# A change to a kernel

A Trainium2 kernel in Tile for eight cores. Each change is traced through the code before it is run; then its result is given, and at the end why.

## The inputs

From the reference program:

~~~python
D_MODEL = 1024
BATCH = 1
SEQ = 1024
DEPTH = 1
CHUNK = 64
N_META = 16
Q_BLOCK = 128
HEAD_DIM = 64
N_HEADS_FOX = 8
N_HEADS_SB = 8
WIDTH_FOX = N_HEADS_FOX * HEAD_DIM
WIDTH_SB = N_HEADS_SB * HEAD_DIM
D_FF = 2816
CONV_WIDTH = 3
EPS = 1e-6
SPLIT_SIZES = (WIDTH_FOX, WIDTH_FOX, WIDTH_FOX, N_HEADS_FOX,
               WIDTH_SB, WIDTH_SB, WIDTH_SB, D_MODEL, D_MODEL)
PROJ_WIDTH = sum(SPLIT_SIZES)
SPLIT_POINTS = tuple(sum(SPLIT_SIZES[:i + 1]) for i in range(len(SPLIT_SIZES) - 1))
kernel_name = "hybrid_fox_stickbreak_convffn_block"
_drawn_inputs = setup_float32
def setup_float32(seed: int = 0) -> dict:
    key = jax.random.key(0)
    ks = jax.random.split(key, 13)
    x = jax.random.normal(ks[0], (BATCH, SEQ, D_MODEL), jnp.float32)
    meta_tokens = jax.random.normal(ks[1], (N_META, D_MODEL), jnp.float32)
    norm_gains = 1.0 + 0.05 * jax.random.normal(ks[2], (DEPTH, 4, D_MODEL), jnp.float32)
    w_in = jax.random.normal(ks[3], (DEPTH, D_MODEL, PROJ_WIDTH), jnp.float32) * D_MODEL ** -0.5
    b_forget = jax.random.uniform(ks[4], (DEPTH, N_HEADS_FOX), jnp.float32, minval=1.0, maxval=6.0)
    w_o_fox = jax.random.normal(ks[5], (DEPTH, WIDTH_FOX, D_MODEL), jnp.float32) * WIDTH_FOX ** -0.5
    w_o_sb = jax.random.normal(ks[6], (DEPTH, WIDTH_SB, D_MODEL), jnp.float32) * WIDTH_SB ** -0.5
    w_out = jax.random.normal(ks[7], (DEPTH, D_MODEL, D_MODEL), jnp.float32) * D_MODEL ** -0.5
    w_up = jax.random.normal(ks[8], (DEPTH, D_MODEL, 2 * D_FF), jnp.float32) * D_MODEL ** -0.5
    conv_w = jax.random.normal(ks[9], (DEPTH, CONV_WIDTH, 2 * D_FF), jnp.float32) * CONV_WIDTH ** -0.5
    conv_b = 0.02 * jax.random.normal(ks[10], (DEPTH, 2 * D_FF), jnp.float32)
    w_down = jax.random.normal(ks[11], (DEPTH, D_FF, D_MODEL), jnp.float32) * D_FF ** -0.5
    return {"x": x, "meta_tokens": meta_tokens, "norm_gains": norm_gains, "w_in": w_in,
            "b_forget": b_forget, "w_o_fox": w_o_fox, "w_o_sb": w_o_sb, "w_out": w_out,
            "w_up": w_up, "conv_w": conv_w, "conv_b": conv_b, "w_down": w_down}
def setup_float32(seed=0):
    import zlib
    import numpy as np
    out = dict(_drawn_inputs(seed))
    spreads = {}
    factors = {'conv_b': 3.51}
    for name, (base, spread) in spreads.items():
        noise = np.random.default_rng([zlib.crc32(name.encode()), seed]).standard_normal(out[name].shape)
        drawn = base * np.exp(spread * noise) if base else spread * noise
        out[name] = __import__('jax').numpy.asarray(drawn.astype(out[name].dtype))
    for name, factor in factors.items():
        out[name] = (out[name] * factor).astype(out[name].dtype)
    return out
def setup_inputs():
    return {k: jnp.asarray(v).astype(jnp.bfloat16) for k, v in setup_float32(0).items()}
~~~

## The kernel

This version passes the check below.

~~~python
from contextlib import ExitStack
import concourse.bass as bass
import concourse.tile as tile
from concourse import mybir
from concourse.libnrt import ArmIdentity, PhysicalAddress, get_dma_mask_from_physical
from concourse.replica_groups import logical_to_physical_core_id
FP32 = mybir.dt.float32
BF16 = mybir.dt.bfloat16
ACT = mybir.ActivationFunctionType
ALU = mybir.AluOpType
AX = mybir.AxisListType
P = 128
L = 1040
LP = 1152
NT = 9
NMETA = 16
D = 1024
KD = 8
FF = 2816
NF = 22
EPS = 1e-6
OWN = 130
OFF_QA, OFF_KA, OFF_VA, OFF_F = 0, 512, 1024, 1536
OFF_QB, OFF_KB, OFF_VB, OFF_GA = 1544, 2056, 2568, 3080
GROUPS = [list(range(8))]
QG = [(0, 384), (384, 768), (768, 1040)]
def input_shard_spec():
    return {}
def kernel(tc, ins, outs):
    nc = tc.nc
    x = ins["x"]
    meta = ins["meta_tokens"]
    w_in = ins["w_in"]
    out = outs[0]
    pid_sp = nc.sync.partition_id()
    pid_dve = nc.vector.partition_id()
    ET = mybir.EngineType
    with tc.sbuf_pool(name="sb", bufs=1) as sb, tc.psum_pool(name="psc", bufs=4) as psc, \
            tc.psum_pool(name="pmx", bufs=2) as pmx, tc.psum_pool(name="pob", bufs=2) as pob, \
            tc.tile_pool(name="dr", bufs=1, space=bass.MemoryType.DRAM) as dr, ExitStack() as es:
        es.enter_context(tc.manual_schedule(engines={ET.Activation, ET.Pool, ET.SP, ET.PE, ET.DVE}))
        def at(offset, shape, dtype, name):
            return sb.tile(shape, dtype, name=name, offset=offset)
        def nbytes(shape, dtype):
            n = 4 if dtype == FP32 else 2
            for s in shape[1:]:
                n *= s
            return (n + 31) // 32 * 32
        class Region:
            def __init__(self, start, end):
                self.p, self.end = start, end
            def tile(self, shape, dtype, name):
                o = self.p
                self.p += nbytes(shape, dtype)
                assert self.p <= self.end, (name, self.p, self.end)
                return sb.tile(shape, dtype, name=name, offset=o)
        def bank(pool=psc, dtype=FP32):
            n = 512 if dtype == FP32 else 1024
            return pool.tile([P, n], dtype, name="bank", tag="bank")
        C = Region(0, 12288)
        RA = Region(12288, 45056)
        RX = Region(45056, 77824)
        RD = Region(77824, 139264)
        RT = Region(139264, 167936)
        RE = Region(167936, 210752)
        nc.scalar.preload_act_table_set("natural_log_exp_and_others")
        ident = C.tile([P, P], BF16, "ident")
        triu = C.tile([P, P], FP32, "triu")
        onesf = C.tile([P, P], FP32, "onesf")
        tri = C.tile([P, P], BF16, "tri")
        neg1 = C.tile([P, P], BF16, "neg1")
        cmask = C.tile([P, P], BF16, "cmask")
        onesd = C.tile([P, P], BF16, "onesd")
        oR = C.tile([P, 8, OWN], BF16, "oR")
        g3bc = C.tile([P, D], BF16, "g3bc")
        gT = C.tile([P, 32], FP32, "gT")
        cw = C.tile([P, 4 * 44], FP32, "cw")
        cwb = C.tile([P, 2, 48], BF16, "cwb")
        gTb = C.tile([P, 32], BF16, "gTb")
        bfc = C.tile([P, 1], BF16, "bfc")
        nbf = C.tile([P, 1], FP32, "nbf")
        oA2A = C.tile([P, 8, OWN], BF16, "oA2A")
        epsT = C.tile([P, 1], FP32, "epsT")
        wqV = RE.tile([P, KD, 129], BF16, "wqV")
        wqQ = RE.tile([P, KD, 128], BF16, "wqQ")
        wqK = RE.tile([P, KD, 128], BF16, "wqK")
        w3 = w_in[0, :, :].rearrange("(k p) n -> p k n", p=P)
        xnat = RX.tile([P, NT, D], BF16, "xnat")
        jk = [RX.tile([P, D], BF16, f"jk{i}") for i in range(2)]
        gnat = RX.tile([32, P], BF16, "gnat")
        cnat = RX.tile([44, 4, P], BF16, "cnat")
        xo = RX.tile([P, D], BF16, "xo")
        xh = RX.tile([2, D], BF16, "xh")
        nc.gpsimd.memset(ident[:], 1.0)
        nc.gpsimd.affine_select(out=ident[:], in_=ident[:], pattern=[[-1, P]], compare_op=ALU.is_equal,
                                fill=0.0, base=0, channel_multiplier=1)
        nc.gpsimd.memset(epsT[:], EPS)
        wg = RA.tile([P, KD, 2048], BF16, "wg")
        hs = dr.tile([18, D], BF16, name="hs")
        def load_x2(t, n):
            nc.sync.dma_start(xnat[:, t:t + n, :],
                              x[0, t * P - NMETA:(t + n) * P - NMETA, :].rearrange("(t p) d -> p t d", p=P))
        def load_wq(w, h, off):
            nc.sync.dma_start(w[:, :, 64 * h:64 * h + 64], w3[:, :, bass.ds(pid_sp * 64 + off, 64)])
        def load_wg(h):
            nc.sync.dma_start(wg[:, :, h * D:h * D + D], w3[:, :, OFF_GA + h * D:OFF_GA + h * D + D])
        nc.sync.dma_start(xnat[0:NMETA, 0, :], meta[:, :])
        nc.sync.dma_start(xnat[NMETA:P, 0, :], x[0, 0:P - NMETA, :])
        load_x2(1, 1)
        load_x2(2, 1)
        nc.scalar.dma_start(gnat[:], ins["norm_gains"][0].rearrange("g (k p) -> (g k) p", p=P))
        load_wq(wqV, 0, OFF_VA)
        load_wq(wqV, 1, OFF_VB)
        nc.sync.dma_start(wqV[:, :, 128:129], w3[:, :, bass.ds(pid_sp + OFF_F, 1)], allow_slow_non_contiguous=True)
        load_wq(wqQ, 0, OFF_QA)
        load_wq(wqQ, 1, OFF_QB)
        load_wq(wqK, 0, OFF_KA)
        load_wq(wqK, 1, OFF_KB)
        load_x2(3, 1)
        load_x2(4, 1)
        load_x2(5, 1)
        load_x2(6, 2)
        nc.sync.dma_start(xnat[0:16, 8, :], x[0, 8 * P - NMETA:8 * P, :])
        nc.sync.dma_start(bfc[:], ins["b_forget"][0, bass.ds(pid_sp, 1)].partition_broadcast(P))
        nc.sync.dma_start(hs[0:2, :], meta[14:16, :])
        nc.sync.dma_start(hs[2:18, :].rearrange("(i r) d -> i r d", r=2),
                          x[0].rearrange("(i r) d -> i r d", r=P)[:, P - 2:P, :])
        load_wg(0)
        nc.sync.dma_start(xo[:], x[0, bass.ds(pid_sp * P, P), :])
        nc.sync.dma_start(cnat[:, 0:3, :], ins["conv_w"][0].rearrange("i (m p) -> m i p", p=P))
        nc.sync.dma_start(cnat[:, 3, :], ins["conv_b"][0].rearrange("(m p) -> m p", p=P))
        nc.sync.dma_start(xh[:], hs[bass.ds(pid_sp * 2, 2), :])
        load_wg(1)
        nc.sync.dma_start(g3bc[:], ins["norm_gains"][0, 3, :].partition_broadcast(P))
        wu3 = ins["w_up"][0].rearrange("(k p) n -> p k n", p=P)
        PIECES = [(0, 5), (5, 10), (10, 15), (15, 22)]
        wup = []
        def alloc_wup(i):
            a, b = PIECES[i]
            n = (b - a) * P
            wup.append(RD.tile([P, KD, 2, n], BF16, f"wup{i}") if i < 3 else
                       at(139264, [P, KD, 2, n], BF16, f"wup{i}"))
        def load_wup(i):
            a, b = PIECES[i]
            for h in range(2):
                nc.sync.dma_start(wup[i][:, :, h, :], wu3[:, :, h * FF + a * P:h * FF + b * P])
        QA = RE.tile([96, LP], BF16, "QA")
        KA = RE.tile([96, LP], BF16, "KA")
        QB = RE.tile([P, LP], BF16, "QB")
        KT = RE.tile([P, LP], BF16, "KT")
        V = RE.tile([P, NT, 256], BF16, "V")
        xT = RE.tile([P, KD, L], BF16, "xT")
        fcol = RE.tile([P, 16], FP32, "fcol")
        nlf = RE.tile([P, 16], FP32, "nlf")
        ssq = RE.tile([P, 16], FP32, "ssq")
        rstd = RE.tile([P, 16], FP32, "rstd")
        c3 = RE.tile([P, NT, P], BF16, "c3")
        nmc = RE.tile([P, NT, P], BF16, "nmc")
        pref = RE.tile([P, 16], FP32, "pref")
        crem = RE.tile([P, 2, 16], FP32, "crem")
        mx = RE.tile([P, NT, 3], FP32, "mx")
        nmf = RE.tile([P, 16], FP32, "nmf")
        def tn(t):
            return min(P, L - t * P)
        def sq_x(t):
            n = tn(t)
            if t == 1:
                nc.vector.tensor_tensor_reduce(jk[1][0:n, :], xnat[0:n, t, :], xnat[0:n, t, :], 1.0, 0.0,
                                               ALU.mult, ALU.add, ssq[0:n, t:t + 1])
            else:
                nc.scalar.activation(jk[0][0:n, :], xnat[0:n, t, :], ACT.Square, accum_out=ssq[0:n, t:t + 1])
        def rs_x(t):
            n = tn(t)
            nc.scalar.activation(rstd[0:n, t:t + 1], ssq[0:n, t:t + 1], ACT.Ln, bias=epsT[0:n], scale=1.0 / D)
            nc.scalar.activation(rstd[0:n, t:t + 1], rstd[0:n, t:t + 1], ACT.Exp, scale=-0.5)
        def scale_x(t):
            n = tn(t)
            nc.vector.tensor_scalar(xnat[0:n, t, :], xnat[0:n, t, :], rstd[0:n, t:t + 1], None, ALU.mult)
        held = {}
        def trans(t):
            n = tn(t)
            tp = bank(psc, BF16)
            tp3 = tp[:].rearrange("p (k n) -> p k n", k=KD)
            for k in range(KD):
                nc.tensor.transpose(tp3[:, k, 0:n], xnat[0:n, t, k * P:(k + 1) * P], ident[0:n, 0:n])
            held[t] = tp3
        def trans_ev(t):
            n = tn(t)
            nc.vector.tensor_copy(xT[:, :, t * P:t * P + n], held[t][:, :, 0:n])
        def vproj(t):
            n = tn(t)
            vp = bank(pmx)
            for k in range(KD):
                nc.tensor.matmul(vp[0:n, 0:129], xT[:, k, t * P:t * P + n], wqV[:, k, :],
                                 start=(k == 0), stop=(k == KD - 1))
            held["v", t] = vp
        def vproj_ev(t):
            n = tn(t)
            vp = held["v", t]
            nc.vector.tensor_copy(V[0:n, t, :].rearrange("p (a n) -> p a n", n=64)[:, 0:4:3, :],
                                  vp[0:n, 0:128].rearrange("p (a n) -> p a n", n=64))
            nc.vector.tensor_copy(fcol[0:n, t:t + 1], vp[0:n, 128:129])
        def qk(gi, m):
            c0, c1 = QG[gi]
            n = c1 - c0
            qp = bank(pob)
            w = (wqQ, wqK)[m]
            for k in range(KD):
                nc.tensor.matmul(qp[:, 0:n], w[:, k, :], xT[:, k, c0:c1], start=(k == 0), stop=(k == KD - 1))
            held["qk", gi, m] = qp
            if gi == 2:
                qk_act(gi, m)
                qk_dve(gi, m)
        def qk_act(gi, m):
            c0, c1 = QG[gi]
            qp, n = held["qk", gi, m], c1 - c0
            if m == 0:
                nc.scalar.mul(QB[64:128, c0:c1], qp[64:128, 0:n], 0.125)
            else:
                nc.scalar.copy(KT[:, c0:c1], qp[:, 0:n])
        def qk_dve(gi, m):
            c0, c1 = QG[gi]
            qp, n = held["qk", gi, m], c1 - c0
            if m == 0:
                nc.vector.tensor_scalar(QA[0:64, c0:c1], qp[0:64, 0:n], 0.125, None, ALU.mult)
            else:
                nc.vector.tensor_copy(KA[0:64, c0:c1], qp[0:64, 0:n])
        SPO = []
        o = 0
        for kb in range(NT):
            SPO.append(o)
            o += L - kb * P
        SPN = o
        sp = RT.tile([P, SPN], BF16, "sp")
        S = RT.tile([P, SPN], BF16, "S")
        def span(kb, a, b):
            return max(a, kb * P), b
        def sb1(gi, kb):
            a, b = QG[gi]
            lo, hi = span(kb, a, b)
            n = hi - lo
            kn = min(P, L - kb * P)
            zp = bank()
            nc.tensor.matmul(zp[:, 0:n], KT[:, kb * P:(kb + 1) * P], QB[:, lo:hi], start=True, stop=True)
            dst = sp[0:kn, SPO[kb] + lo - kb * P:SPO[kb] + hi - kb * P]
            nc.scalar.activation(dst, zp[0:kn, 0:n], ACT.Softplus)
            if lo == kb * P:
                w = min(P, n)
                dd = sp[0:kn, SPO[kb]:SPO[kb] + w]
                nc.gpsimd.affine_select(out=dd, in_=dd, pattern=[[1, w]], compare_op=ALU.is_gt,
                                        fill=0.0, base=0, channel_multiplier=-1)
        def sb1s(gi, kb):
            a, b = QG[gi]
            lo, hi = span(kb, a, b)
            lo2 = max(a, (kb + 1) * P)
            if lo2 < hi:
                d, e = SPO[kb] - kb * P, SPO[kb + 1] - (kb + 1) * P
                lo3 = min(hi, max(a, (kb + 2) * P))
                if lo3 > lo2:
                    nc.vector.tensor_copy(S[:, d + lo2:d + lo3], sp[:, e + lo2:e + lo3])
                if lo3 < hi:
                    nc.vector.tensor_tensor(S[:, d + lo3:d + hi], S[:, e + lo3:e + hi], sp[:, e + lo3:e + hi], ALU.add)
        def kbs(gi):
            return list(range(min(NT, (QG[gi][1] + P - 1) // P)))
        def scale_w(eng, j):
            eng.tensor_tensor(w6[:, :, j, :], w6[:, :, j, :], gTb[:, 0:8].unsqueeze(2).broadcast_to([P, KD, 64]), ALU.mult)
        def scale_w(eng, w, h):
            eng.tensor_tensor(w[:, :, 64 * h:64 * h + 64], w[:, :, 64 * h:64 * h + 64],
                              gTb[:, 0:8].unsqueeze(2).broadcast_to([P, KD, 64]), ALU.mult)
        def warm(n):
            wb = bank(pmx)
            for _ in range(n):
                nc.tensor.matmul(wb[:, 0:P], ident[:], ident[:], start=True, stop=True)
        nc.gpsimd.memset(fcol[:], 1.0e4)
        warm(28)
        sq_x(0)
        sq_x(1)
        rs_x(0)
        gtp = bank(psc, BF16)
        nc.tensor.transpose(gtp[:, 0:32], gnat[:], ident[0:32, 0:32])
        scale_x(0)
        nc.vector.tensor_copy(gTb[:], gtp[:, 0:32])
        warm(4)
        trans(0)
        sq_x(2)
        rs_x(1)
        scale_x(1)
        rs_x(2)
        trans_ev(0)
        warm(4)
        trans(1)
        scale_w(nc.gpsimd, wqV, 1)
        nc.gpsimd.tensor_tensor(wqV[:, :, 128], wqV[:, :, 128], gTb[:, 0:8], ALU.mult)
        scale_x(2)
        nc.vector.tensor_copy(gT[:], gtp[:, 0:32])
        scale_w(nc.vector, wqV, 0)
        trans_ev(1)
        warm(4)
        trans(2)
        vproj(0)
        trans_ev(2)
        vproj(1)
        scale_w(nc.vector, wqQ, 0)
        scale_w(nc.gpsimd, wqQ, 1)
        scale_w(nc.gpsimd, wqK, 1)
        vproj_ev(0)
        scale_w(nc.vector, wqK, 0)
        vproj_ev(1)
        vproj(2)
        nc.gpsimd.memset(V[:, :, 64:128], 1.0)
        nc.gpsimd.memset(V[:, :, 128:192], 0.0)
        nc.gpsimd.memset(V[:, 8, 0:64], 0.0)
        nc.gpsimd.memset(V[:, 8, 192:256], 0.0)
        nc.gpsimd.memset(QB[0:64, :], 0.0)
        nc.gpsimd.memset(KT[:, 1024:LP], 0.0)
        nc.gpsimd.memset(tri[:], -1.0)
        nc.gpsimd.affine_select(out=tri[:], in_=tri[:], pattern=[[-1, P]], compare_op=ALU.is_ge,
                                fill=0.0, base=0, channel_multiplier=1)
        nc.gpsimd.memset(neg1[:], -1.0)
        nc.gpsimd.memset(onesf[:], 1.0)
        nc.gpsimd.memset(triu[:], 1.0)
        nc.gpsimd.affine_select(out=triu[:], in_=triu[:], pattern=[[1, P]], compare_op=ALU.is_ge,
                                fill=0.0, base=0, channel_multiplier=-1)
        nc.gpsimd.memset(c3[:], 0.0)
        nc.gpsimd.memset(c3[:, :, 64:66], 1.0)
        nc.gpsimd.memset(nmc[:], 0.0)
        nc.gpsimd.memset(QA[64:96, :], 1.0)
        nc.gpsimd.memset(QA[64:66, :], 0.0)
        nc.gpsimd.memset(KA[:, 1024:LP], 0.0)
        nc.gpsimd.memset(cmask[:], 0.0)
        nc.gpsimd.affine_select(out=cmask[:], in_=cmask[:], pattern=[[-1, P]], compare_op=ALU.is_ge,
                                fill=-1e30, base=0, channel_multiplier=1)
        nc.gpsimd.memset(mx[:], -3.0e38)
        nc.gpsimd.memset(mx[:, 8, :], 0.0)
        nc.gpsimd.memset(onesd[:], 1.0 / D)
        nc.gpsimd.memset(sp[:, SPO[8]:SPN], 0.0)
        nc.gpsimd.tensor_scalar(nbf[:], bfc[:], -1.0, None, ALU.mult)
        qk(0, 0)
        vproj_ev(2)
        sq_x(3)
        rs_x(3)
        scale_x(3)
        qk(0, 1)
        trans(3)
        sq_x(4)
        rs_x(4)
        scale_x(4)
        trans_ev(3)
        trans(4)
        vproj(3)
        sq_x(5)
        rs_x(5)
        scale_x(5)
        trans_ev(4)
        trans(5)
        qk_act(0, 0)
        vproj(4)
        sq_x(6)
        rs_x(6)
        scale_x(6)
        vproj_ev(3)
        qk_dve(0, 0)
        trans_ev(5)
        qk_act(0, 1)
        trans(6)
        vproj(5)
        sq_x(7)
        rs_x(7)
        scale_x(7)
        vproj_ev(4)
        trans_ev(6)
        qk_dve(0, 1)
        trans(7)
        sq_x(8)
        rs_x(8)
        qk(1, 0)
        vproj(6)
        scale_x(8)
        trans_ev(7)
        vproj_ev(5)
        trans(8)
        qk(1, 1)
        vproj_ev(6)
        trans_ev(8)
        qk_act(1, 0)
        for kb in reversed(kbs(0)):
            sb1(0, kb)
        qk_dve(1, 0)
        qk_act(1, 1)
        vproj(7)
        qk_dve(1, 1)
        vproj_ev(7)
        for kb in reversed(kbs(0)):
            sb1s(0, kb)
        es.close()
        es.enter_context(tc.manual_schedule(engines={ET.Activation, ET.SP}))
        for kb in (5, 4, 3):
            sb1(1, kb)
        vproj(8)
        vproj_ev(8)
        nc.scalar.activation(nlf[:, 0:9], fcol[:, 0:9], ACT.Softplus, bias=nbf[:], scale=-1.0)
        for kb in (2, 1, 0):
            sb1(1, kb)
        qk(2, 0)
        qk(2, 1)
        for kb in reversed(kbs(1)):
            sb1s(1, kb)
        hT = at(210752, [P, KD, OWN], BF16, "hT")
        xTo = C.tile([P, KD, OWN], BF16, "xTo")
        def own_rows():
            for h in range(2):
                tb = bank(psc, BF16)
                for k in range(4):
                    kk = h * 4 + k
                    nc.tensor.transpose(tb[:, k * OWN + 2:(k + 1) * OWN], xo[:, kk * P:(kk + 1) * P], ident[:])
                for k in range(4):
                    kk = h * 4 + k
                    nc.tensor.transpose(tb[:, k * OWN:k * OWN + 2], xh[:, kk * P:(kk + 1) * P], ident[0:2, 0:2])
                nc.vector.tensor_copy(hT[:, h * 4:h * 4 + 4, :], tb[:, 0:4 * OWN].rearrange("p (k n) -> p k n", k=4))
            tb = bank(psc, BF16)
            for i in range(4):
                nc.tensor.transpose(tb[:, 44 * i:44 * i + 44], cnat[:, i, :], ident[0:44, 0:44])
            nc.vector.tensor_copy(cw[:], tb[:, 0:176])
            nc.vector.tensor_copy(cwb[:, :, 0:44], tb[:, 0:88].rearrange("p (a n) -> p a n", a=2))
            for k in range(KD):
                nc.vector.tensor_scalar(xTo[:, k, :], xT[:, k, bass.ds(pid_dve * P + 14, OWN)], gT[:, k:k + 1], None, ALU.mult)
        MG = [(0, 3), (3, 6), (6, 8)]
        sg = at(167936, [P, 16, OWN], BF16, "sg")
        def gates(i):
            half, (ma, mb) = i // 3, MG[i % 3]
            gp = bank(pmx)
            for m in range(ma, mb):
                for k in range(KD):
                    c = half * D + m * P
                    nc.tensor.matmul(gp[:, (m - ma) * OWN:(m - ma + 1) * OWN], wg[:, k, c:c + P], xTo[:, k, :],
                                     start=(k == 0), stop=(k == KD - 1))
            nm_ = mb - ma
            dst, src = sg[:, half * 8 + ma:half * 8 + mb, :], gp[:, 0:nm_ * OWN].rearrange("p (m n) -> p m n", n=OWN)
            if half == 0:
                nc.vector.tensor_copy(dst, src)
            else:
                nc.scalar.activation(dst, src, ACT.Sigmoid)
        nc.gpsimd.memset(pref[:, 0:1], 0.0)
        nc.vector.tensor_tensor_scan(pref[:, 1:9], onesf[:, 0:8], nlf[:, 0:8], 0.0, ALU.mult, ALU.add)
        cp = bank(pmx)
        nc.tensor.matmul(cp[:, 0:9], triu[:], nlf[:, 0:9], start=True, stop=False)
        nc.tensor.matmul(cp[:, 0:9], onesf[:], pref[:, 0:9], start=False, stop=True)
        nc.vector.tensor_copy(c3[:, :, 66], cp[:, 0:9])
        nc.vector.tensor_tensor(crem[:, 0, 0:9], cp[:, 0:9], c3[:, :, 66], ALU.subtract)
        nc.vector.tensor_copy(c3[:, :, 67], crem[:, 0, 0:9])
        nc.vector.tensor_tensor(c3[:, :, 68], crem[:, 0, 0:9], c3[:, :, 67], ALU.subtract)
        def spread(src, ts, dst, nrow):
            for i in range(0, len(ts), 4):
                tt = ts[i:i + 4]
                rp = bank(pmx)
                for j, t in enumerate(tt):
                    nc.tensor.matmul(rp[:, j * P:(j + 1) * P], src[:, t, :], ident[:], start=True, stop=True)
                lo, hi = tt[0] * P, min(L, (tt[-1] + 1) * P)
                nc.vector.tensor_copy(dst[64:64 + nrow, lo:hi], rp[64:64 + nrow, 0:hi - lo])
        for kb in (8, 7, 6):
            sb1(2, kb)
        own_rows()
        spread(c3, list(range(NT)), KA, 5)
        for kb in (5, 4):
            sb1(2, kb)
        for kb in (3, 2):
            sb1(2, kb)
        for kb in (1, 0):
            sb1(2, kb)
        for kb in reversed(kbs(2)):
            sb1s(2, kb)
        nc.scalar.preload_act_table_set("natural_log_exp_and_others")
        alloc_wup(0)
        load_wup(0)
        wo = at(45056, [P, 8, D], BF16, "wo")
        nc.sync.dma_start(wo[0:64], ins["w_o_fox"][0].rearrange("(r p) n -> p r n", p=64))
        nc.sync.dma_start(wo[64:128], ins["w_o_sb"][0].rearrange("(r p) n -> p r n", p=64))
        wout = at(61440, [P, KD, D], BF16, "wout")
        nc.sync.dma_start(wout[:], ins["w_out"][0].rearrange("(k p) n -> p k n", p=P))
        for i in (1, 2):
            alloc_wup(i)
            load_wup(i)
        def fox1(i):
            qn = tn(i)
            kend = min(L, (i + 1) * P)
            nch = (kend + 511) // 512
            for c in range(nch):
                c0, c1 = c * 512, min(kend, c * 512 + 512)
                mp = bank(pmx)
                last = c1 == kend
                nc.tensor.matmul(mp[0:qn, 0:c1 - c0], QA[0:69, i * P:i * P + qn], KA[0:69, c0:c1], start=True, stop=not last)
                if last:
                    nc.tensor.matmul(mp[0:qn, i * P - c0:i * P - c0 + qn], ident[:, 0:qn], cmask[:, 0:qn], start=False, stop=True)
                nc.vector.tensor_reduce(mx[0:qn, i, c:c + 1], mp[0:qn, 0:c1 - c0], AX.X, ALU.max)
        def fox1n(gi):
            ts = list(range(QG[gi][0] // P, (QG[gi][1] + P - 1) // P))
            s = slice(ts[0], ts[-1] + 1)
            nc.vector.tensor_reduce(nmf[:, s], mx[:, s, :], AX.X, ALU.max, negate=True)
            nc.vector.tensor_copy(nmc[:, s, 64], nmf[:, s])
            nc.vector.tensor_tensor(nmc[:, s, 65], nmf[:, s], nmc[:, s, 64], ALU.subtract)
            spread(nmc, ts, QA, 2)
        PT = [RT.tile([P, 384], BF16, f"PT{i}") for i in range(6)]
        rec = [RT.tile([64, 384], FP32, f"rec{i}") for i in range(2)]
        sums = {}
        obs = {}
        def put(r0, a, b, op):
            def seg(lo, hi, s0, ns, c0):
                if ns == 1:
                    op(oA2A[r0:r0 + 64, s0, c0:c0 + hi - lo], lo - a, hi - a, 1)
                else:
                    op(oA2A[r0:r0 + 64, s0:s0 + ns, c0:c0 + P], lo - a, hi - a, ns)
            if a == 0:
                seg(14, 16, 0, 1, 0)
            t = max(a, 16)
            while t < b:
                s, c = (t - 16) // P, (t - 16) % P
                if c:
                    e = min(b, t + P - c)
                    seg(t, e, s, 1, 2 + c)
                else:
                    ns = (b - t) // P
                    if ns:
                        e = t + ns * P
                        seg(t, e, s, ns, 2)
                    else:
                        e = b
                        seg(t, e, s, 1, 2)
                t = e
        def score(which, gi, kb, slot):
            a, b = QG[gi]
            lo, hi = span(kb, a, b)
            n = hi - lo
            kn = min(P, L - kb * P)
            sc = bank()
            if which == 0:
                nc.tensor.matmul(sc[:, 0:n], KA[0:69, kb * P:(kb + 1) * P], QA[0:69, lo:hi], start=True, stop=True)
            else:
                lo2 = max(a, (kb + 1) * P)
                nc.tensor.matmul(sc[:, 0:n], KT[:, kb * P:(kb + 1) * P], QB[:, lo:hi], start=True, stop=False)
                nc.tensor.matmul(sc[:, 0:n], tri[:], sp[:, SPO[kb] + lo - kb * P:SPO[kb] + hi - kb * P],
                                 start=False, stop=not (lo2 < hi))
                if lo2 < hi:
                    nc.tensor.matmul(sc[:, lo2 - lo:n], neg1[:], S[:, SPO[kb] + lo2 - kb * P:SPO[kb] + hi - kb * P],
                                     start=False, stop=True)
            pt_ = PT[slot % 6]
            nc.scalar.activation(pt_[0:kn, 0:n], sc[0:kn, 0:n], ACT.Exp)
            if lo == kb * P:
                w = min(P, n)
                nc.gpsimd.affine_select(out=pt_[0:kn, 0:w], in_=pt_[0:kn, 0:w], pattern=[[1, w]],
                                        compare_op=ALU.is_ge if which == 0 else ALU.is_gt,
                                        fill=0.0, base=0, channel_multiplier=-1)
        def pv(which, gi, kb, slot):
            a, b = QG[gi]
            lo, hi = span(kb, a, b)
            n = hi - lo
            kn = min(P, L - kb * P)
            nkb = len(kbs(gi))
            first = kb == kbs(gi)[0]
            if first:
                obs[which, gi] = bank(pob)
            ob = obs[which, gi]
            nc.tensor.matmul(ob[:, lo - a:hi - a], V[0:kn, kb, which * P:which * P + P], PT[slot % 6][0:kn, 0:n],
                             start=first, stop=(kb == nkb - 1))
            if kb == nkb - 1:
                n = b - a
                def shaped(t, c0, c1, ns):
                    v = t[:, c0:c1]
                    return v.rearrange("p (s n) -> p s n", s=ns) if ns > 1 else v
                if which == 1:
                    put(64, a, b, lambda dst, c0, c1, ns: nc.vector.tensor_copy(dst, shaped(ob[64:128], c0, c1, ns)))
                else:
                    r = rec[gi % 2]
                    nc.scalar.activation(r[:, 0:n], ob[64:128, 0:n], ACT.Ln)
                    nc.scalar.activation(r[:, 0:n], r[:, 0:n], ACT.Exp, scale=-1.0)
                    put(0, a, b, lambda dst, c0, c1, ns: nc.vector.tensor_tensor(
                        dst, shaped(ob[0:64], c0, c1, ns), shaped(r, c0, c1, ns), ALU.mult))
        def halo(r0):
            nc.vector.tensor_copy(oA2A[r0:r0 + 64, 1:8, 0:2], oA2A[r0:r0 + 64, 0:7, P:P + 2])
        def send(cc, r0):
            cc.remote_dma_broadcast_einops(oR[r0:r0 + 64], oA2A[r0:r0 + 64], remote_sem=cc.sems[r0 // 64],
                                           rearrange="R p S f -> S p R f")
        with tc.collective(replica_groups=GROUPS, shared_outs=[oR[:]], sems=2) as cc:
            units = [(1, gi, kb) for gi in range(3) for kb in kbs(gi)] + [(0, gi, kb) for gi in range(3) for kb in kbs(gi)]
            fx = list(range(NT))
            LA = 3
            for i in range(len(units) + LA):
                if i < len(units):
                    w, gi, kb = units[i]
                    score(w, gi, kb, i)
                if i >= LA:
                    w, gi, kb = units[i - LA]
                    pv(w, gi, kb, i - LA)
                if i >= 1 and fx:
                    t = fx.pop(0)
                    fox1(t)
                    if t in (2, 5, 8):
                        fox1n({2: 0, 5: 1, 8: 2}[t])
                if i >= LA and units[i - LA] == (1, 2, 8):
                    halo(64)
                    send(cc, 64)
            halo(0)
            send(cc, 0)
            for i, r0 in enumerate((0, 64)):
                cc.wait_inc(cc.sems[i], 16, acquire=[oR[r0:r0 + 64]])
        alloc_wup(3)
        load_wup(3)
        for i in (0, 1, 2):
            gates(i)
        nc.scalar.activation(sg[:, 0:8, :], sg[:, 0:8, :], ACT.Sigmoid)
        for i in (3, 4, 5):
            gates(i)
        nc.scalar.preload_act_table_set("natural_log_exp_and_others")
        es.close()
        es.enter_context(tc.manual_schedule(engines={ET.Activation, ET.SP, ET.DVE}))
        M1 = Region(180224, 210752)
        MC = Region(61440, 77824)
        z = M1.tile([P, KD, OWN], BF16, "z")
        t1 = [M1.tile([P, 3, OWN], BF16, f"t1{i}") for i in range(2)]
        v3 = lambda t, n: t[:, 0:n * OWN].rearrange("p (m n) -> p m n", n=OWN)
        for gi, (ma, mb) in enumerate(MG):
            nm_ = mb - ma
            ya, yb = bank(), bank()
            for m in range(ma, mb):
                for r in range(8):
                    for (yy, r0) in ((ya, 0), (yb, 64)):
                        nc.tensor.matmul(yy[:, (m - ma) * OWN:(m - ma + 1) * OWN], wo[r0:r0 + 64, r, m * P:(m + 1) * P],
                                         oR[r0:r0 + 64, r, :], start=(r == 0), stop=(r == 7))
            nc.vector.tensor_tensor(t1[0][:, 0:nm_, :], v3(ya, nm_), sg[:, ma:mb, :], ALU.mult)
            nc.vector.tensor_tensor(t1[1][:, 0:nm_, :], v3(yb, nm_), sg[:, 8 + ma:8 + mb, :], ALU.mult)
            nc.vector.tensor_tensor(z[:, ma:mb, :], t1[0][:, 0:nm_, :], t1[1][:, 0:nm_, :], ALU.add)
        sq = M1.tile([P, KD, OWN], BF16, "sq")
        mg = M1.tile([P, KD, OWN], BF16, "mg")
        h2 = M1.tile([P, KD, OWN], BF16, "h2")
        h2g = M1.tile([P, KD, OWN], BF16, "h2g")
        xn2 = M1.tile([P, KD, OWN], BF16, "xn2")
        rs1 = M1.tile([P, OWN], BF16, "rs1")
        rs2 = M1.tile([P, OWN], BF16, "rs2")
        lnm = M1.tile([P, OWN], FP32, "lnm")
        h2n = M1.tile([P, D], BF16, "h2n")
        def gain(g, ma, mb):
            return gT[:, 8 * g + ma:8 * g + mb].unsqueeze(2).broadcast_to([P, mb - ma, OWN])
        def rowbc(r, n):
            return r[:].unsqueeze(1).broadcast_to([P, n, OWN])
        msp = bank(pmx)
        for gi, (ma, mb) in enumerate(MG):
            nm_ = mb - ma
            mp = bank()
            for m in range(ma, mb):
                for k in range(KD):
                    nc.tensor.matmul(mp[:, (m - ma) * OWN:(m - ma + 1) * OWN], wout[:, k, m * P:(m + 1) * P], z[:, k, :],
                                     start=(k == 0), stop=(k == KD - 1))
            nc.scalar.activation(sq[:, ma:mb, :], v3(mp, nm_), ACT.Square)
            nc.vector.tensor_tensor(mg[:, ma:mb, :], v3(mp, nm_), gain(1, ma, mb), ALU.mult)
        for m in range(KD):
            nc.tensor.matmul(msp[:, 0:OWN], onesd[:], sq[:, m, :], start=(m == 0), stop=(m == KD - 1))
        nc.scalar.activation(lnm[:], msp[:, 0:OWN], ACT.Ln, bias=epsT[:])
        nc.scalar.activation(rs1[:], lnm[:], ACT.Exp, scale=-0.5)
        HH = [(0, 4), (4, 8)]
        wb = bank(pob)
        for i in range(40):
            nc.tensor.matmul(wb[:, 0:OWN], wout[:, i % KD, 0:P], z[:, i % KD, :], start=True, stop=True)
        for (ma, mb) in HH:
            nc.vector.tensor_tensor(mg[:, ma:mb, :], mg[:, ma:mb, :], rowbc(rs1, mb - ma), ALU.mult)
            nc.vector.tensor_tensor(h2[:, ma:mb, :], mg[:, ma:mb, :], hT[:, ma:mb, :], ALU.add)
            if ma == 0:
                nc.scalar.activation(sq[:, ma:mb, :], h2[:, ma:mb, :], ACT.Square)
            else:
                nc.vector.tensor_tensor(sq[:, ma:mb, :], h2[:, ma:mb, :], h2[:, ma:mb, :], ALU.mult)
        for (ma, mb) in HH:
            nc.vector.tensor_tensor(h2g[:, ma:mb, :], h2[:, ma:mb, :], gain(2, ma, mb), ALU.mult)
        msp2 = bank(pmx)
        for m in range(KD):
            nc.tensor.matmul(msp2[:, 0:OWN], onesd[:], sq[:, m, :], start=(m == 0), stop=(m == KD - 1))
        wb = bank(pob)
        for i in range(14):
            nc.tensor.matmul(wb[:, 0:OWN], wout[:, i % KD, 0:P], h2g[:, i % KD, :], start=True, stop=True)
        nc.scalar.activation(lnm[:], msp2[:, 0:OWN], ACT.Ln, bias=epsT[:])
        nc.scalar.activation(rs2[:], lnm[:], ACT.Exp, scale=-0.5)
        es.close()
        es.enter_context(tc.manual_schedule(engines={ET.Activation, ET.SP}))
        for (ma, mb) in HH:
            nc.vector.tensor_tensor(xn2[:, ma:mb, :], h2g[:, ma:mb, :], rowbc(rs2, mb - ma), ALU.mult)
        nc.scalar.preload_act_table_set("gelu_apprx_tanh_and_others")
        wda = at(12288, [P, 16, D], BF16, "wda")
        wdb = at(167936, [P, 6, D], BF16, "wdb")
        wd3 = ins["w_down"][0].rearrange("(k p) n -> p k n", p=P)
        nc.sync.dma_start(wda[:, 0:8, :], wd3[:, 0:8, :])
        nc.sync.dma_start(wda[:, 8:16, :], wd3[:, 8:16, :])
        nc.sync.dma_start(wdb[:], wd3[:, 16:22, :])
        es.close()
        es.enter_context(tc.manual_schedule(engines={ET.Activation}))
        aT = MC.tile([P, NF, P], BF16, "aT")
        acc = [[M1.tile([P, 3, P], FP32, f"acc{i}{h}") for h in range(2)] for i in range(3)]
        gl = [MC.tile([P, 3, P], BF16, f"gl{i}") for i in range(2)]
        tt_ = [MC.tile([P, 3, P], BF16, f"tt{i}") for i in range(4)]
        def piece_of(j):
            for i, (a, b) in enumerate(PIECES):
                if a <= j < b:
                    return i, j - a
        def ffn_close(g):
            j0, j1 = 3 * g, min(NF, 3 * g + 3)
            nj = j1 - j0
            g_ = gl[g % 2]
            nc.scalar.activation(g_[:, 0:nj, :], acc[g % 3][0][:, 0:nj, :], ACT.Gelu_apprx_tanh)
            nc.gpsimd.tensor_tensor(aT[:, j0:j1, :], g_[:, 0:nj, :], acc[g % 3][1][:, 0:nj, :], ALU.mult)
        NG = (NF + 2) // 3
        for g in range(NG):
            j0, j1 = 3 * g, min(NF, 3 * g + 3)
            for h in range(2):
                up = bank()
                ac = acc[g % 3][h]
                for j in range(j0, j1):
                    pi, jj = piece_of(j)
                    for k in range(KD):
                        nc.tensor.matmul(up[:, (j - j0) * OWN:(j - j0 + 1) * OWN], wup[pi][:, k, h, jj * P:(jj + 1) * P],
                                         xn2[:, k, :], start=(k == 0), stop=(k == KD - 1))
                def tap(i, j):
                    return up[:, (j - j0) * OWN + i:(j - j0) * OWN + i + P], h * 22 + j, ac[:, j - j0, :]
                for j in range(j0, j1):
                    u, ch, aj = tap(2, j)
                    nc.scalar.activation(aj, u, ACT.Identity, bias=cw[:, 132 + ch:133 + ch], scale=cw[:, 88 + ch:89 + ch])
                nj = j1 - j0
                u3 = up[:, 0:nj * OWN].rearrange("p (m n) -> p m n", n=OWN)
                ts = [tt_[2 * ((2 * g + h) % 2) + i] for i in range(2)]
                for i in (1, 0):
                    wb = cwb[:, i, h * 22 + j0:h * 22 + j1].unsqueeze(2).broadcast_to([P, nj, P])
                    nc.vector.tensor_tensor(ts[i][:, 0:nj, :], u3[:, :, i:i + P], wb, ALU.mult)
                nc.vector.tensor_tensor(ts[0][:, 0:nj, :], ts[0][:, 0:nj, :], ts[1][:, 0:nj, :], ALU.add)
                nc.gpsimd.tensor_tensor(ac[:, 0:nj, :], ac[:, 0:nj, :], ts[0][:, 0:nj, :], ALU.add)
                if h == 0 and g > 0:
                    ffn_close(g - 1)
            if g == 1:
                hp = bank(pmx, BF16)
                for m in range(KD):
                    nc.tensor.transpose(hp[:, m * P:(m + 1) * P], h2[:, m, 2:OWN], ident[:])
                nc.scalar.copy(h2n[:], hp[:])
        ffn_close(NG - 1)
        nc.scalar.preload_act_table_set("natural_log_exp_and_others")
        H = P // 2
        tmp = at(150592, [P, D], FP32, "tmp")
        ys = at(139264, [P, D], BF16, "ys")
        yg = at(143360, [P, D], BF16, "yg")
        jk3 = at(147456, [P, 512], BF16, "jk3")
        yb16 = at(148480, [P, D], BF16, "yb16")
        ss3 = at(150528, [P, 8], FP32, "ss3")
        outg = at(45056, [P, 8, D], BF16, "outg")
        o3 = out[0].rearrange("(r p) f -> p r f", p=P)
        def down(hf):
            q0, qo = hf * H, (1 - hf) * H
            qs = slice(q0, q0 + H)
            pieces = [(0, 512), (512, 1024)] if hf == 0 else [(0, 512), (512, 832), (832, 1024)]
            for hh, (ca, cb) in enumerate(pieces):
                sl = slice(ca, cb)
                n = cb - ca
                fo = bank(pob)
                for j in range(NF):
                    c0 = (j % 2) * H
                    w = wda[:, j, sl] if j < 16 else wdb[:, j - 16, sl]
                    nc.tensor.matmul(fo[c0:c0 + H, 0:n], aT[:, j, qs], w, start=(j < 2), stop=(j >= NF - 2))
                nc.scalar.copy(tmp[qs, sl], fo[qo:qo + H, 0:n])
                nc.vector.tensor_tensor(ys[qs, sl], fo[qs, 0:n], tmp[qs, sl], ALU.add)
                nc.scalar.activation(jk3[qs, 0:n], ys[qs, sl], ACT.Square, accum_out=ss3[qs, hh:hh + 1])
                nc.vector.tensor_tensor(yg[qs, sl], ys[qs, sl], g3bc[qs, sl], ALU.mult)
            nc.vector.tensor_tensor(ss3[qs, 3:4], ss3[qs, 0:1], ss3[qs, 1:2], ALU.add)
            if hf == 1:
                nc.vector.tensor_tensor(ss3[qs, 3:4], ss3[qs, 3:4], ss3[qs, 2:3], ALU.add)
            nc.scalar.activation(ss3[qs, 4:5], ss3[qs, 3:4], ACT.Ln, bias=epsT[qs], scale=1.0 / D)
            nc.scalar.activation(ss3[qs, 5:6], ss3[qs, 4:5], ACT.Exp, scale=-0.5)
            nc.vector.tensor_scalar(yg[qs, :], yg[qs, :], ss3[qs, 5:6], None, ALU.mult)
            nc.vector.tensor_tensor(yb16[qs, :], yg[qs, :], h2n[qs, :], ALU.add)
        plan = {}
        for k in range(256):
            nd, phys = divmod(k, 128)
            logical = ArmIdentity(k, n=256).logical
            dst = logical_to_physical_core_id(logical - logical % 8, nd)
            plan[k] = (logical % 8, dst, get_dma_mask_from_physical(phys, dst))
        arrivals = sum(bin(plan[k][2]).count("1") for k in range(8) if plan[k][0])
        def gather(cc, hf):
            qs = slice(hf * H, hf * H + H)
            for arm in tc.SwitchCoreId([mybir.EngineType.Pool, mybir.EngineType.SP], n=256):
                r, dst, mask = plan[int(arm)]
                if r == 0:
                    if hf == 0:
                        cc.wait_entry_barrier(synchronizes=[outg[:]])
                    cc.wait_inc(cc.sems[hf], arrivals, acquire=[outg[qs]])
                    nc.sync.dma_start(o3[qs, 1:8], outg[qs, 1:8, :])
                else:
                    pa = PhysicalAddress.from_phys(dst, node_id=arm.node_id_4)
                    cc.remote_dma(outg[qs, r, :], yb16[qs], remote_sem=cc.sems[hf], pid=pa.pnc,
                                  routing_id=pa.rid, dma_engine_mask=mask)
            nc.sync.dma_start(o3[qs, 0], yb16[qs, :])
        with tc.collective(replica_groups=GROUPS, shared_outs=[outg[:]], sems=2) as cc:
            for hf in range(2):
                down(hf)
                gather(cc, hf)
~~~

## The check

Each version is built for the chip and then run in the instruction-level simulator with its race detector on. The run must end, and the outputs must be finite and agree with the reference within bounds. A version can fail by a data race, a semaphore race, a deadlock, NaN or inf, wrong values, a read of memory that it has not written, or a refusal by the build. The simulator fills memory that was never written with NaN and refuses most reads of bytes that still belong to an earlier tile. Tile gives a tile its slot at its first write; tiles of one tag take their slots in the order in which the code first writes them, while other ready work may be reordered; a deadlock over slots is found when the kernel is built.

## Change 1, to the kernel above

~~~diff
--- before.py
+++ after.py
@@ -164,7 +164,7 @@
             return min(P, L - t * P)
         def sq_x(t):
             n = tn(t)
-            if t == 1:
+            if t in (1, 4, 6):
                 nc.vector.tensor_tensor_reduce(jk[1][0:n, :], xnat[0:n, t, :], xnat[0:n, t, :], 1.0, 0.0,
                                                ALU.mult, ALU.add, ssq[0:n, t:t + 1])
             else:
@@ -173,16 +173,16 @@
             n = tn(t)
             nc.scalar.activation(rstd[0:n, t:t + 1], ssq[0:n, t:t + 1], ACT.Ln, bias=epsT[0:n], scale=1.0 / D)
             nc.scalar.activation(rstd[0:n, t:t + 1], rstd[0:n, t:t + 1], ACT.Exp, scale=-0.5)
+        dg = [RE.tile([P, P], BF16, f"dg{i}") for i in range(3)]
         def scale_x(t):
-            n = tn(t)
-            nc.vector.tensor_scalar(xnat[0:n, t, :], xnat[0:n, t, :], rstd[0:n, t:t + 1], None, ALU.mult)
+            nc.vector.tensor_scalar(dg[t % 3][0:tn(t), 0:tn(t)], ident[0:tn(t), 0:tn(t)], rstd[0:tn(t), t:t + 1], None, ALU.mult)
         held = {}
         def trans(t):
             n = tn(t)
             tp = bank(psc, BF16)
             tp3 = tp[:].rearrange("p (k n) -> p k n", k=KD)
             for k in range(KD):
-                nc.tensor.transpose(tp3[:, k, 0:n], xnat[0:n, t, k * P:(k + 1) * P], ident[0:n, 0:n])
+                nc.tensor.matmul(tp3[:, k, 0:n], xnat[0:n, t, k * P:(k + 1) * P], dg[t % 3][0:n, 0:n], start=True, stop=True)
             held[t] = tp3
         def trans_ev(t):
             n = tn(t)
@@ -341,38 +341,38 @@
         rs_x(3)
         scale_x(3)
         qk(0, 1)
+        sq_x(4)
         trans(3)
-        sq_x(4)
+        sq_x(5)
         rs_x(4)
+        trans_ev(3)
         scale_x(4)
-        trans_ev(3)
         trans(4)
         vproj(3)
-        sq_x(5)
         rs_x(5)
         scale_x(5)
         trans_ev(4)
         trans(5)
         qk_act(0, 0)
+        sq_x(6)
+        sq_x(7)
         vproj(4)
-        sq_x(6)
         rs_x(6)
+        vproj_ev(3)
         scale_x(6)
-        vproj_ev(3)
-        qk_dve(0, 0)
         trans_ev(5)
-        qk_act(0, 1)
         trans(6)
         vproj(5)
-        sq_x(7)
         rs_x(7)
+        qk_act(0, 1)
         scale_x(7)
+        qk_dve(0, 0)
         vproj_ev(4)
         trans_ev(6)
-        qk_dve(0, 1)
         trans(7)
         sq_x(8)
         rs_x(8)
+        qk_dve(0, 1)
         qk(1, 0)
         vproj(6)
         scale_x(8)
@@ -477,9 +477,9 @@
         nc.sync.dma_start(wo[64:128], ins["w_o_sb"][0].rearrange("(r p) n -> p r n", p=64))
         wout = at(61440, [P, KD, D], BF16, "wout")
         nc.sync.dma_start(wout[:], ins["w_out"][0].rearrange("(k p) n -> p k n", p=P))
-        for i in (1, 2):
-            alloc_wup(i)
-            load_wup(i)
+        alloc_wup(1)
+        load_wup(1)
+        alloc_wup(2)
         def fox1(i):
             qn = tn(i)
             kend = min(L, (i + 1) * P)
@@ -602,6 +602,8 @@
             send(cc, 0)
             for i, r0 in enumerate((0, 64)):
                 cc.wait_inc(cc.sems[i], 16, acquire=[oR[r0:r0 + 64]])
+        nc.gpsimd.tensor_copy(wup[2][0:1, 0, :, 0:1], oR[0:1, 0:2, 0:1])
+        load_wup(2)
         alloc_wup(3)
         load_wup(3)
         for i in (0, 1, 2):
@@ -676,11 +678,11 @@
             nc.tensor.matmul(wb[:, 0:OWN], wout[:, i % KD, 0:P], h2g[:, i % KD, :], start=True, stop=True)
         nc.scalar.activation(lnm[:], msp2[:, 0:OWN], ACT.Ln, bias=epsT[:])
         nc.scalar.activation(rs2[:], lnm[:], ACT.Exp, scale=-0.5)
-        es.close()
-        es.enter_context(tc.manual_schedule(engines={ET.Activation, ET.SP}))
         for (ma, mb) in HH:
             nc.vector.tensor_tensor(xn2[:, ma:mb, :], h2g[:, ma:mb, :], rowbc(rs2, mb - ma), ALU.mult)
         nc.scalar.preload_act_table_set("gelu_apprx_tanh_and_others")
+        es.close()
+        es.enter_context(tc.manual_schedule(engines={ET.Activation, ET.SP}))
         wda = at(12288, [P, 16, D], BF16, "wda")
         wdb = at(167936, [P, 6, D], BF16, "wdb")
         wd3 = ins["w_down"][0].rearrange("(k p) n -> p k n", p=P)
~~~

### Trace

1. The diff, hunk by hunk.
   - `sq_x`: tiles 4 and 6 join tile 1 on VectorE, with scratch `jk[1]` and `ssq` columns 4 and 6.
   - `dg`: three [128,128] BF16 tiles are added in `RE`. `scale_x` now writes `ident * rstd` into `dg[t % 3]` and leaves `xnat` alone.
   - `trans`: `nc.tensor.transpose(..., ident)` becomes `nc.tensor.matmul(tp3[:, k, 0:n], xnat..., dg[t % 3]..., start=True, stop=True)`. The target is still `bank(psc, BF16)`.
   - Prologue: `sq_x`, `rs_x`, `trans_ev`, `scale_x`, `vproj_ev`, `qk_act` and `qk_dve` calls are reordered.
   - `wup[2]`: it is allocated as before, but its load moves after the first collective, behind a GpSimd copy from `oR`.
   - The `es.close()` before `xn2` moves below the table preload.

2. `sq_x` on VectorE. The call reads `xnat[0:n, t, :]` twice and writes `jk[1]` and `ssq[:, t]`. For t=4 and t=6, n=128. All operands are in SBUF and start at partition 0, so no two-quadrant input arises. `rs_x(4)` reads `ssq[:,4:5]` on ScalarE after the VectorE write, which Tile orders by semaphore. `jk[1]` is rewritten at t=1, 4, 6 on one engine and never read. `sq_x` still sees the raw rows, because `xnat` is no longer scaled. This place holds.

3. Space in `RE`, in bytes, because the margin is narrow. The region is 210752-167936 = 42816.
   - `wqV` 2080, `wqQ` 2048, `wqK` 2048: 6176.
   - `QA`, `KA`, `QB`, `KT` at 2304 each: 15392.
   - `V` 4608: 20000. `xT` 16640: 36640.
   - `fcol`, `nlf`, `ssq`, `rstd` at 64 each: 36896.
   - `c3` and `nmc` at 2304 each: 41504.
   - `pref` 64, `crem` 128, `mx` 128, `nmf` 64: 41888.
   - `dg` 3*256 = 768: 42656.

   That leaves 160 bytes, so the region assert holds. `dg` lies at 209824 to 210592. `M1` ends near 180224+26464 = 206688, and `hT` starts at 210752, so neither touches `dg`.

4. Arithmetic of the new transpose. `out = lhsT.T @ rhs`, with lhsT = `xnat[0:n, t, k*P:(k+1)*P]` ([n,128]) and rhs = `dg[0:n,0:n]`, gives [128,n] with column q scaled by `rstd[q]`. That is the wanted scaled transpose. At t=0 slot 0 is used, at t=4 slot 1. At t=8 n=16 and slot 2: `scale_x(8)` writes [0:16,0:16] and the matmul reads exactly that. The part of `dg` that `trans` reads is written before each read, and `ident` is built by GpSimd before `scale_x(0)`. Rounding `rstd` to BF16 costs one rounding per row, comparable to the earlier rounding of the product. Values are not the worry.

5. Is the destination legal for a plain matmul? `tp = bank(psc, BF16)` calls `pool.tile([P, 1024], BF16)`, and `tp3[:, k, 0:n]` is a BF16 view of it. The old instruction was a transpose, and the Trainium skill's PSUM page states that TensorE writes fp32 on trn2 except in transposes, which write the input dtype uncast. It lists bf16 output of non-transpose matmuls as a capability of the next generation only. The new instruction is not a transpose: it multiplies by a diagonal of `rstd`, and the call is `nc.tensor.matmul`, with no transpose flag printed. Its output dtype is therefore one the trn2 rule does not allow. The first trip, `trans(0)`, already issues it: k=0, out [128,128] BF16.

6. Could it be read as fp32 and so be legal? Eight blocks of 128 fp32 columns would take 4096 bytes, and a bank is 2048. The tile is 1024 BF16 elements, exactly 2048 bytes, and `trans_ev` copies `held[t][:, :, 0:n]` as BF16. No bitcast appears, so the output stays BF16. The builder's own check is not printed. The rule points to a refusal, though a builder that tolerates a narrow output would let this through.

7. Were it accepted, would the `has_written` bits hurt? Each of the eight matmuls has `start=True, stop=True` on its own columns and nothing accumulates. Clearing bits for the bank leaves earlier data in place. No wrong sum follows.

8. The reordered prologue, PSUM rings first. `pmx` has 2 slots: `vproj(3)` and `vproj(4)` hold both, `vproj_ev(3)` precedes `vproj(5)`, and `vproj_ev(4)` precedes `vproj(6)`. `pob` has 2 slots: `qk(0,0)` and `qk(0,1)` hold both until `qk(1,0)`. Before it stand `qk_act(0,0)`, `qk_act(0,1)`, `qk_dve(0,0)` and `qk_dve(0,1)`. `psc` has 4 slots, and each `trans_ev(t)` comes at most a few calls after its `trans(t)`; for example `trans_ev(3)` precedes `trans(4)`.

   On fixed queues, VectorE runs `sq_x(4)`, `trans_ev(3)`, `scale_x(4)`, where `scale_x(4)` needs ScalarE's `rs_x(4)`. ScalarE runs `sq_x(5)` before that, needing only `xnat`. `sq_x(6)` on VectorE precedes `vproj_ev(3)` and needs only the load. No cycle forms.

9. `dg` reuse. `scale_x(6)` rewrites slot 0 after `trans(3)` read it, and `scale_x(7)` rewrites slot 1 after `trans(4)`. These are write-after-read hazards on tracked tiles, with both readers already earlier in program order, so Tile's dependencies close them.

10. `wup[2]`. `nc.gpsimd.tensor_copy(wup[2][0:1, 0, :, 0:1], oR[0:1, 0:2, 0:1])` is [1,2,1] on both sides, SBUF to SBUF, legal for GpSimd. `oR` is acquired by `cc.wait_inc(..., acquire=[oR[r0:r0 + 64]])` for both halves, and partition 0 lies in the first. The two copied elements are overwritten by `load_wup(2)`, a tracked write after write. `RD` holds 3*20480 = 61440 bytes exactly, as before. SP now stalls on the collective before `load_wup(2)`, but every DMA that the sends depend on was issued earlier, so this delays rather than locks.

11. The moved `es.close()`. The two `xn2` operations fall under fixed VectorE order, after `rs2` on ScalarE. The gelu preload follows the `Exp` that makes `rs2`. The `wda` loads over `wg`'s bytes still follow in the next section. Nothing waits backwards.

12. Weighing. Space, slots, order and arithmetic all close. One place stays open: a non-transpose matmul with a BF16 PSUM output, met by the first `trans(0)` on every schedule and certain if the builder enforces the trn2 rule. The forecast is a refusal at build; the remaining doubt is that this check is not printed.

Verdict before the run: the build refuses it (chance of passing: 35 in 100).

### Result

The version was refused by the build.

~~~text
AssertionError: matmul output must be fp32 out.dtype=bfloat16
~~~

## Trying a fix

Step 5 found this fault: the message's `out.dtype=bfloat16` is `tp3`, a view of `bank(psc, BF16)`, written by `nc.tensor.matmul` where a transpose stood. Step 6 gives the size to supply: 4096 bytes of fp32, so two `psc` banks per tile. The diagonal scaling remains a matmul.

~~~diff
--- before.py
+++ after.py
@@ -180,12 +180,12 @@
         def trans(t):
             n = tn(t)
-            tp = bank(psc, BF16)
-            tp3 = tp[:].rearrange("p (k n) -> p k n", k=KD)
+            tp3 = [bank(psc)[:].rearrange("p (k n) -> p k n", k=4) for _ in range(2)]
             for k in range(KD):
-                nc.tensor.matmul(tp3[:, k, 0:n], xnat[0:n, t, k * P:(k + 1) * P], dg[t % 3][0:n, 0:n], start=True, stop=True)
+                nc.tensor.matmul(tp3[k // 4][:, k % 4, 0:n], xnat[0:n, t, k * P:(k + 1) * P], dg[t % 3][0:n, 0:n], start=True, stop=True)
             held[t] = tp3
         def trans_ev(t):
             n = tn(t)
-            nc.vector.tensor_copy(xT[:, :, t * P:t * P + n], held[t][:, :, 0:n])
+            for h in range(2):
+                nc.vector.tensor_copy(xT[:, h * 4:h * 4 + 4, t * P:t * P + n], held[t][h][:, :, 0:n])
         def vproj(t):
             n = tn(t)
~~~

Both halves are now fp32 tiles of one bank, and the copies round to BF16 in `xT`. Every `trans_ev(t)` precedes `trans(t + 1)`, so in code order `psc` needs to hold at most two of these banks at a time, plus `gtp` around `trans(0)` and `trans(1)`: three of four slots. SBUF totals stay the same. The risks left are the BF16 rounding of `rstd` against the bounds, and a fault in the moved `wup[2]` load that the refusal hid. Both look small. Chance of passing: 85 in 100.

The patched version passed the check.

The run confirms that fp32 targets in two `psc` banks satisfy the build, and that BF16 `dg` values stay within the bounds; the patched version was not run on a chip. The patch cures the fault for the check and keeps the diagonal scaling. It costs one more `psc` bank and one more `nc.vector.tensor_copy` per tile. No other printed matmul has a BF16 target. The moved `wup[2]` load passed only with the rest.

## Why change 1 failed

The deciding rule is the builder's own, and the Trainium skill's PSUM page agrees: on trn2 TensorE writes fp32, except that transposes write the input dtype uncast. In the passing kernel that exception covered the BF16 bank, because `trans` issued `nc.tensor.transpose` with `ident`. A product with a `dg` tile is an ordinary matmul, outside the exception.

On a chip. The build refuses this version, so no program exists and nothing reaches a chip.

The trace in hindsight. The forecast was right, and for the right cause. Step 5 decided it, and step 6 added that no bitcast turns the tile into fp32. The space total of step 3 holds on a recount: 42656 of 42816 bytes.

Step 6 left open whether the builder enforces the rule, a check not printed; the result settles that it does. Its 4096 bytes rule out one bank, not the method: the patched version spreads them over two.

No second fault showed. The `dg` arithmetic and slot reuse of steps 4 and 9, the reordered prologue of step 8, the later load of `wup[2]` and the moved `es.close()` all stand in the patched version, which passed as a whole.

To carry over. When a change turns a TensorE transpose into a matmul, for example by swapping the identity for a scaled diagonal, check the dtype of the PSUM tile it writes: the narrow output allowed to a transpose is refused for a matmul, and an fp32 tile of the same shape may exceed a bank and have to be split over two, with the pool's slots counted again.
